# A change to a kernel

A Trainium2 kernel in raw Bass. Each change is traced through the code before it is run; then its result is given, and at the end why.

## The inputs

From the reference program:

~~~python
D_MODEL = 1024
BATCH = 1
SEQ = 256
DEPTH = 2
GRID_W = 64
CTX_LEN = 256
EPS = 1e-6
N_MOD = 6
DN_QK_HEADS = 8
DN_V_HEADS = 16
DN_HEAD_DIM = 128
DN_REP = DN_V_HEADS // DN_QK_HEADS
DN_KEY_W = DN_QK_HEADS * DN_HEAD_DIM
DN_VAL_W = DN_V_HEADS * DN_HEAD_DIM
DN_CONV_W = 2 * DN_KEY_W + DN_VAL_W
DN_IN_W = DN_CONV_W + DN_VAL_W + 4 * DN_V_HEADS
DN_CONV = 5
DN_CHUNK = 64
ATT_Q_HEADS = 8
ATT_KV_HEADS = 2
ATT_GROUP = ATT_Q_HEADS // ATT_KV_HEADS
ATT_HEAD_DIM = 128
ATT_Q_W = ATT_Q_HEADS * ATT_HEAD_DIM
ATT_KV_W = ATT_KV_HEADS * ATT_HEAD_DIM
ATT_IN_W = ATT_Q_W + 2 * ATT_KV_W
ATT_BLOCK = 128
ROPE_THETA = 10000.0
PEER_HEADS = 8
PEER_N_KEYS = 128
PEER_N_EXPERTS = PEER_N_KEYS * PEER_N_KEYS
PEER_QUERY_DIM = 256
PEER_HALF = PEER_QUERY_DIM // 2
PEER_TOPK = 16
PEER_TOKEN_BLOCK = 128
N_DN_LAYERS = (DEPTH + 1) // 2
N_ATT_LAYERS = DEPTH // 2
N_EVEN = (DEPTH + 1) // 2
N_ODD = DEPTH // 2
A_GROUPS = 4
A_CHUNK = 128
A_WIDTH = D_MODEL // 2
B_HEADS = 8
D_FF = 2816
def setup_inputs(seed=0):
    out = dict(first_inputs(seed))
    for name, value in second_inputs(seed + 1).items():
        if name != "x":
            out[name + "_2"] = value
    return out
def setup_inputs(seed=0):
    import zlib
    import numpy as np
    out = dict(_drawn_inputs(seed))
    spreads = {}
    factors = {'norm1_g': 5.161,
     'norm2_g': 4.017,
     'dn_norm_g': 6.973,
     'att_qn_g': 8.0,
     'att_kn_g': 8.0,
     'ev_q_norm_2': 8.0,
     'ev_k_norm_2': 8.0,
     'ev_v_norm_2': 3.838,
     'od_a_re_2': 64.0,
     'od_a_im_2': 18.418,
     'od_log_dt_2': 20.508,
     'od_b_re_2': 31.416,
     'od_b_im_2': 30.04,
     'od_c_re_2': 31.424,
     'od_c_im_2': 31.088,
     'ffn_conv_b_2': 3.439}
    for name, (base, spread) in spreads.items():
        noise = np.random.default_rng([zlib.crc32(name.encode()), seed]).standard_normal(out[name].shape)
        drawn = base * np.exp(spread * noise) if base else spread * noise
        out[name] = jnp.asarray(drawn.astype(out[name].dtype))
    for name, factor in factors.items():
        out[name] = (out[name] * factor).astype(out[name].dtype)
    return out
~~~

## The kernel

This version passes the check below. Parts that the changes do not touch are left out, as marked.

~~~python
import itertools
from contextlib import ExitStack
import numpy as np
import concourse.bass as bass
import concourse.mybir as mybir
F32 = mybir.dt.float32
BF16 = mybir.dt.bfloat16
U32 = mybir.dt.uint32
ALU = mybir.AluOpType
ACT = mybir.ActivationFunctionType
AX = mybir.AxisListType.X
MUL, ADD, SUB = ALU.mult, ALU.add, ALU.subtract
LEVELS = [1, 2, 4, 8, 16]
NEG = -1.0e30
def constants():
    i = np.arange(128)
    r, c = i[:, None], i[None, :]
    parts = {
        "ident": r == c, "le": r <= c, "gt": r > c, "ge": r >= c, "lt": r < c,
        "mid0": (r <= c) * 1.0 - (r < 64), "mid1": (r >= c) * 1.0 - (r >= 64), "ones": np.ones((128, 128)), "iota": np.broadcast_to(c[:, 0:16], (128, 16)),
# ... lines 21 to 83 left out
class Kit:
    def __init__(self, nc, ins, out, ctx):
# ... lines 86 to 88 left out
        psum = ctx.enter_context(nc.psum_tensor("psum", [128, 8, 512], F32))
        self.banks = [psum[:, b, :] for b in range(8)]
# ... lines 91 to 95 left out
        self.cv = self.tensor("consts", self.nconst)
# ... lines 97 to 120 left out
    def const(self, name, a=0, n=None):
        o, w = self.off[name]
        return self.cv[:, o + a:o + (w if n is None else a + n)]
# ... lines 124 to 129 left out
class Stage:
    def __init__(self, k, name):
        self.k, self.name = k, name
        self.P, self.V, self.S, self.G = (k.count(f"{n}_{name}") for n in ("pe", "dve", "act", "pool"))
        self.before = k.stages[-1] if k.stages else None
# ... lines 135 to 157 left out
    def turn(self, e, out, in_):
        n = in_.shape[0]
        return e.transpose(out, in_, self.k.const("ident")[0:n, 0:n])
# ... lines 161 to 163 left out
class TokenProj:
    def __init__(self, st, name, hT, KC, W, N, ntile, done, banks=None, base=0):
        self.st, self.name, self.hT, self.KC, self.W, self.N = st, name, hT, KC, W, N
        self.ntile, self.done, self.base = ntile, done, base
        self.banks = list(range(8)) if banks is None else banks
# ... lines 169 to 179 left out
    def pe(self, e, first=0):
        ring, P, nb = self.st.k.ring, self.st.P, len(self.banks)
        for n0, nw in self.cols()[first:]:
# ... lines 183 to 201 left out
    def __init__(self, st, name, hT, KC, W, N, nt, done, banks, base=0):
        self.st, self.name, self.hT, self.KC, self.W, self.N = st, name, hT, KC, W, N
        self.nt, self.done, self.banks, self.base = nt, done, banks, base
# ... lines 205 to 229 left out
class Norm:
# ... lines 231 to 244 left out
        st, S = self.st, self.st.S
# ... lines 246 to 255 left out
        st, S = self.st, self.st.S
# ... lines 257 to 301 left out
    def pe_busy(self, e):
        for _ in range(self.BUSY):
            self.st.turn(e, self.st.k.banks[3][:, 0:128], self.st.k.const("ident"))
# ... lines 305 to 317 left out
class Turn:
    def __init__(self, st, name, pieces, banks=(0, 1, 2, 3)):
        self.st, self.name, self.banks = st, name, banks
# ... lines 321 to 333 left out
    def pe(self, e):
        for g, (src, dst, m, marks) in enumerate(self.groups):
# ... lines 336 to 356 left out
class Begin(Stage):
# ... lines 358 to 362 left out
    def pool(self, e):
        k, i = self.k, self.k.i
        e.memset(k.warm[0], 1.0).then_inc(*self.G.up())
        e.dma_start(k.cv, i["consts"][:, 0:k.nconst]).then_inc(*self.lc.up("c"))
        for name, d in (("ctx", 0), ("x", 2)):
            e.dma_start(k.X[:, d:d + 2, :], i[name][0].rearrange("(t p) d -> p t d", p=128)).then_inc(*self.lx.up())
    def sp(self, e):
        i = self.k.i
        for n, (name, l) in enumerate(VECS):
# ... lines 372 to 395 left out
class Ada(Stage):
# ... lines 397 to 408 left out
    def act(self, e):
        self.enter(e)
        e.wait_ge(*self.V.at("zero"))
        for v, name in enumerate((("c", 0), ("c_ctx", None))):
# ... lines 413 to 431 left out
    def pe_turn(self, e, n):
        e.wait_ge(*self.V.at(("row", n)))
        for c in range(4):
            q, o = n * 4 + c, n * 512 + c * 128
            m = e.matmul(self.k.banks[3][:, 2 * q:2 * q + 2], self.rows[:, o:o + 128], self.k.const("sel32")[:, 0:2], start=True, stop=True)
# ... lines 437 to 454 left out
class DeltaNet(Stage):
# ... lines 456 to 573 left out
    def sp_rows(self, e, half, i, ch):
# ... lines 575 to 581 left out
        for b, r in enumerate(self.quarters()):
# ... lines 583 to 598 left out
    def sp_late(self, e, half, j):
        for l, n in self.LATE[half][j:j + 2]:
            ada_rows(self.k, e, self.aring, "late", l, n)
    def pool_bias(self, e, half, m):
        for j, (l, n) in enumerate(self.LATE[half][4 * m:4 * m + 4]):
            e.dma_start(self.gb[m % 2][32 * j:32 * j + 2, :], self.k.i["ada_b"][l][512 * n:512 * n + 512].partition_broadcast(2),
                        ).then_inc(*self.l_gb[m % 2].up(("b", half, m)))
    def pool_store(self, e, half, m):
        e.wait_ge(*self.V.at(("fin", half, m)))
        for j, (l, n) in enumerate(self.LATE[half][4 * m:4 * m + 4]):
# ... lines 609 to 635 left out
    def pool(self, e):
# ... lines 637 to 648 left out
        for half in range(2):
# ... lines 650 to 656 left out
            for n, v in enumerate((1, 0)):
# ... lines 658 to 660 left out
    def pe(self, e):
# ... lines 662 to 681 left out
        for half in range(2):
# ... lines 683 to 686 left out
            for j, (kind, c, n) in enumerate(self.jobs(half)):
# ... lines 688 to 693 left out
                for q in range(8):
                    m = e.matmul(self.job_bank(j), w[:, q, j % 2 * 128:(j % 2 + 1) * 128], self.hT[:, q, :], start=q == 0, stop=q == 7)
                    if q == 7:
                        m.then_inc(*P.up(("cv", half, j)))
# ... lines 698 to 726 left out
            self.z[half].pe(e, 1)
            for q in range(2):
                e.wait_ge(*self.V.at(("zg", half, 3 - q, 512)))
            for t in range(4):
                for h0 in (0, 4):
                    b = t * 2 + h0 // 4
                    if b < 4:
                        e.wait_ge(*self.S.at(("z", half, b, 512)))
                    for h in range(4):
                        m = self.turn(e, k.banks[b][:, h * 128:(h + 1) * 128], self.O[:, t, h0 + h, :])
                    m.then_inc(*P.up(("oT", half, t, h0)))
            e.wait_ge(*self.S.at(("oT", half)))
            e.wait_ge(*self.V.at(("oT", half)))
            for k0 in range(0, 8, 2):
                key = ("dn", "out", half, k0)
                e.wait_ge(*ring.ready(key))
                w = ring.buf(key).rearrange("p (k n) -> p k n", k=2)
                for t in range(4):
                    for nh in range(2):
                        for q in range(2):
                            m = e.matmul(k.banks[t * 2 + nh], self.oT[:, k0 + q, t * 128:(t + 1) * 128],
                                         w[:, q, nh * 512:(nh + 1) * 512], start=k0 + q == 0, stop=k0 + q == 7)
                        m.then_inc(*P.up(("y", half, t, nh)))
                ring.free(key, P)
    def pe_gates(self, e):
        e.wait_ge(*self.l_lev.at("l"))
        e.wait_ge(*self.V.at("gsum"))
        for t in range(4):
            m = e.matmul(self.k.banks[5][:, t * 64:(t + 1) * 64], self.gsum[:, t * 128:(t + 1) * 128], self.id64,
                         start=True, stop=True)
        m.then_inc(*self.P.up("gt"))
    def pe_late(self, e, half, j):
        if j and j % 4 == 0:
            e.wait_ge(*self.V.at(("fin", half, j // 4 - 1)))
        elif j:
            e.wait_ge(*self.V.at(("arow", half, j - 1)))
        elif half:
            e.wait_ge(*self.V.at("cols0"))
        l, n = self.LATE[half][j]
        pe_ada_rows(self, e, self.aring, "late", l, n, self.k.banks[3], ("arow", half, j))
    def pe_mod(self, e, half, j):
        b = self.k.banks[3]
        if j and j % 4 == 0 and j <= len(self.LATE[half]):
            e.wait_ge(*self.V.at(("arow", half, j - 1)))
            for q in range(4):
                m = e.matmul(b[32 * q:32 * q + 32, :], self.k.const("sel32"), self.arows[q], start=True, stop=True,
                             tile_position=(0, 32 * q))
            m.then_inc(*self.P.up(("fin", half, j // 4 - 1)))
        if half and j == 0:
            e.wait_ge(*self.l_crow.at("c0"))
            self.turn(e, b[:, 0:32], self.crow[0:32, :]).then_inc(*self.P.up("cols0"))
        if half and j == 13:
            e.wait_ge(*self.l_crow.at("c1"))
            e.wait_ge(*self.V.at(("fin", 1, 2)))
            self.turn(e, b[:, 0:64], self.crow[0:64, :]).then_inc(*self.P.up("cols1"))
    def pe_rows(self, e, half, j):
        if half == 0 and j == 1:
            e.wait_ge(*self.V.at("gate"))
        e.wait_ge(*self.S.at(("silu", half, j)))
        if half == 0 and j == 10:
            e.wait_ge(*self.V.at("gcr"))
        if j == 15:
            e.wait_ge(*self.V.at((half, 0, self.chains[1], "DTq")))
        elif j >= 12:
            e.wait_ge(*self.S.at(("rows", half, j - 1)))
        elif j == 11:
            e.wait_ge(*self.S.at(("evac", half, 11)))
        elif j >= 4:
            e.wait_ge(*self.S.at(("rows", half, j - 2 if j == 10 else j - 4)))
        kind, c, n = self.jobs(half)[j]
        src = self.qT[:, n, :] if kind == "q" else self.cvs[j % 2]
        for t in range(4):
            m = self.turn(e, self.row_bank(j)[:, t * 128:(t + 1) * 128], src[:, t * 128:(t + 1) * 128])
        m.then_inc(*self.P.up(("rw", half, j)))
    def pe_keys(self, e, half, n):
        e.wait_ge(*self.V.at(("kts", half)))
        e.wait_ge(*self.S.at(("rows", half, (10, 9, 6, 7)[n])))
        for t in range(4):
            m = self.turn(e, self.k.banks[4 + n][:, t * 128:(t + 1) * 128], self.kt[:, t, n, :])
        m.then_inc(*self.P.up(("kT", half, n)))
# ... lines 807 to 817 stand in the diff
        self.enter(e)
        self.norm.act_features(e)
        e.wait_ge(*self.l_alog.at("l"))
        e.activation(self.rows[:, 0, :], self.rows[:, 0, :], ACT.Exp, bias=0.0, scale=1.0).then_inc(*S.up("alog"))
        e.wait_ge(*self.V.at("dt"))
        e.activation(self.sp_, self.g, ACT.Abs, bias=0.0, scale=1.0).then_inc(*S.up())
        e.wait_ge(*S.now())
        e.activation(self.sp_, self.sp_, ACT.Exp, bias=0.0, scale=-1.0).then_inc(*S.up("sp1"))
        e.wait_ge(*self.V.at("sp2"))
        e.activation(self.sp_, self.sp_, ACT.Ln, bias=0.0, scale=1.0).then_inc(*S.up("sp3"))
        e.wait_ge(*self.V.at("g"))
        for n in range(4):
            e.activation(self.be[:, n], self.gates[:, n, :, 0:16], ACT.Sigmoid, bias=0.0, scale=1.0).then_inc(*S.up("be"))
        for half in range(2):
            if half:
                self.meet(e, S, "half")
            turns = self.in_turns(self.act_chain, e, half)
            for j, (kind, c, n) in enumerate(self.jobs(half)):
                if j:
                    self.act_rows(e, half, j - 1)
                if j == 10:
                    for m in range(2):
                        e.wait_ge(*self.V.at(("ssr", half, m)))
                        ss = (self.ssq, self.ssk)[m]
                        e.activation(ss, ss, ACT.Sqrt, bias=0.0, scale=1.0).then_inc(*S.up(("ssd", half, m)))
                if j in (11, 12):
                    h = 3 if j == 11 else 1
                    e.wait_ge(*self.P.at(("kT", half, h)))
                    e.activation(self.kT[:, h, :], k.banks[4 + h], ACT.Copy, bias=0.0, scale=1.0).then_inc(*S.up(("kTe", half, h)))
                if half == 0 and j == 8:
                    e.wait_ge(*self.P.at("sums"))
                    bv = k.banks[6].rearrange("p (n d w h) -> p n d w h", n=4, d=2, w=4)
                    for t in range(4):
                        for w, dst in enumerate((self.egc, self.erl, self.egl)):
                            e.activation(dst[:, t], bv[:, t, :, w, :], ACT.Exp, bias=0.0, scale=1.0).then_inc(*S.up("sums"))
                    for dst, sign in ((self.gcs, 1.0), (self.ngc, -1.0)):
                        for t in range(4):
                            e.activation(dst[:, t], bv[:, t, :, 3, :], ACT.Copy, bias=0.0, scale=sign).then_inc(*S.up("gcs"))
                e.wait_ge(*self.P.at(("cv", half, j)))
                e.wait_ge(*(self.V.at(("conv", half, j - 2)) if j >= 2 else self.V.at(("pads", half))))
                e.activation(self.pads[j % 2][:, :, 2:258], self.job_bank(j).rearrange("p (s t) -> p s t", s=2), ACT.Copy,
                             bias=0.0, scale=1.0).then_inc(*S.up(("evac", half, j)))
                first = self.chains
                early = j - self.EARLY + 1
                if early == 0:
                    self.act_decay(e, half, 0, first[1], "D")
                if early in (0, 1, 2, 3):
                    next(turns)
                    next(turns)
                if early == 0:
                    for ch in first[0:2]:
                        self.act_decay(e, half, 0, ch, "DT")
                e.wait_ge(*self.V.at(("conv", half, j)))
                dst = self.qT[:, n, :] if kind == "q" else self.cvs[j % 2]
                e.activation(dst, self.cvs[j % 2], ACT.Silu, bias=0.0, scale=1.0).then_inc(*S.up(("silu", half, j)))
                if early == -1:
                    self.act_decay(e, half, 0, first[0], "D")
                elif early == 2:
                    e.wait_ge(*k.gates[half].at("all"))
                    for ch in first[2:4]:
                        for name in ("D", "DT"):
                            self.act_decay(e, half, 0, ch, name)
                if early in (0, 1, 2):
                    next(turns)
                    next(turns)
            for _ in range(3):
                next(turns)
            self.act_rows(e, half, 15)
            for _ in turns:
                pass
            self.meet(e, S, ("chain", half))
            e.wait_ge(*self.V.at(("om", half)))
            e.activation(self.st, self.st, ACT.Sqrt, bias=0.0, scale=1.0).then_inc(*S.up(("osd", half)))
            for n0 in (0, 512):
                for t in range(4):
                    q = t % 2
                    e.wait_ge(*self.z[half].mark(t, n0))
                    g = n0 // 512 * 4 + t - 2
                    if g >= 0:
                        e.wait_ge(*self.V.at(("zg", half, g % 4, g // 4 * 512)))
# ... lines 898 to 904 left out
        S = self.S
# ... lines 906 to 919 left out
    def dve(self, e):
# ... lines 921 to 929 left out
        e.wait_ge(*self.P.at("gt"))
# ... lines 931 to 942 left out
        for half in range(2):
# ... lines 944 to 948 left out
            for j, (kind, c, n) in enumerate(self.jobs(half)):
# ... lines 950 to 990 left out
            e.tensor_scalar(self.st, self.st, 1.0 / 128, 1e-06, MUL, ADD).then_inc(*V.up(("om", half)))
            e.wait_ge(*self.S.at(("osd", half)))
            e.reciprocal(self.st, self.st).then_inc(*V.up())
            e.wait_ge(*V.now())
            for t in range(4):
                e.tensor_tensor(O[:, t], O[:, t], self.st[:, t, :].unsqueeze(2).to_broadcast([128, 8, 128]), MUL,
                                ).then_inc(*V.up(("unit", half)))
            e.wait_ge(*V.now())
            for n0 in (0, 512):
                for t in range(4):
                    q = t % 2
                    ov = O[:, t].rearrange("p h d -> p (h d)")[:, n0:n0 + 512]
                    e.wait_ge(*self.S.at(("z", half, t, n0)))
                    e.tensor_tensor(ov, ov, self.zs[:, q * 512:q * 512 + 512], MUL).then_inc(*V.up(("zg", half, t, n0)))
            for t in range(4):
                e.wait_ge(*self.P.at(("oT", half, t, 0)))
                e.tensor_scalar(self.oT[:, 0:4, t * 128:(t + 1) * 128], k.banks[t * 2].rearrange("p (h n) -> p h n", h=4),
                                k.vc[:, 88:89], None, MUL).then_inc(*V.up(("oT", half)))
            for t in range(4):
                e.wait_ge(*self.l_gs.at((half, 1)))
                for nh in range(2):
                    x = k.X[:, t, nh * 512:(nh + 1) * 512]
                    e.wait_ge(*self.P.at(("y", half, t, nh)))
                    e.wait_ge(*V.now())
                    e.tensor_tensor(self.scr, k.banks[t * 2 + nh], self.gs[t // 2][:, nh * 512:(nh + 1) * 512], MUL).then_inc(*V.up())
                    e.wait_ge(*V.now())
                    e.tensor_tensor(x, x, self.scr, ADD).then_inc(*V.up())
    def place(self, half, ch, i):
        hg, d = ch
        n = ((0, 1, 2, 3) if d == 0 else (1, 0, 3, 2))[i]
        return n, slice(n * 128, (n + 1) * 128), half * 8 + hg * 4
    def near(self):
        out = []
        for other in range(2):
            for b in range(4):
                c = b ^ other
                out.append((slice(32 * b, 32 * b + 32), slice(32 * c, 32 * c + 32), slice(32 * other, 32 * other + 32)))
        for a in range(2):
            out.append((slice(64 * a, 64 * a + 64), slice(64 - 64 * a, 128 - 64 * a), slice(64, 128)))
        return out
    def corners(self, l, d):
        s = 1 << l
        out = []
        for b in range(0, 128, 2 * s):
            low, high = slice(b, b + s), slice(b + s, b + 2 * s)
            out.append((high, low) if d == 0 else (low, high))
        return out
    def quarters(self):
        return [slice(32 * b, 32 * b + 32) for b in range(4)]
    def masks(self, d):
        return [self.k.const(n) for n in (("le", "gt") if d == 0 else ("ge", "lt"))]
    def two(self, ch):
        b = 2 * (ch[0] * 2 + ch[1])
        return self.k.banks[b], self.k.banks[b + 1]
    PHASES, LAG = 24, 12
    def in_turns(self, program, e, half, behind=()):
        first, second = (program(e, half, self.chains[a:a + 2]) for a in (0, 2))
        behind = iter(behind)
        for n in range(4 * self.PHASES + self.LAG):
            if n < 4 * self.PHASES:
                next(first)
            if n >= self.LAG:
                next(second)
            if n > 4 * self.PHASES:
                next(behind, None)
            yield
    def pe_z_first(self, e, half):
        ring, P, z = self.k.ring, self.P, self.z[half]
        e.wait_ge(*self.V.at((half, 3, self.chains[0], "S")))
        e.wait_ge(*self.V.at((half, 3, self.chains[1], "S")))
        for k0 in (0, 4):
            key = (self.name, z.name, 0, k0)
            e.wait_ge(*ring.ready(key))
            w = ring.buf(key).rearrange("p (k n) -> p k n", k=4)
            for t in range(4):
                for q in range(4):
                    m = e.matmul(z.bank(t, 0), self.hT[:, k0 + q, t * 128:(t + 1) * 128], w[:, q, :], start=k0 + q == 0,
                                 stop=k0 + q == 7)
                    if q == 1:
                        yield
# ... lines 1071 to 1076 stand in the diff
        late = pair[0] != self.chains[0]
        for i in range(4):
            first = i == 0
            key = lambda name, ch: (half, i, ch, name)
            for ch in pair:
                n = self.place(half, ch, i)[0]
                bv = self.two(ch)[0][:, 0:256].rearrange("p (q n) -> p q n", q=2)
                if not first:
                    e.wait_ge(*V.at((half, i - 1, ch, "S")))
                elif late:
                    e.wait_ge(*S.at(("rows", half, 14) if ch[1] else ("evac", half, 14)))
                else:
                    e.wait_ge(*S.at(("kTe", half, 1)))
                    e.wait_ge(*V.at(("kTe", half, 0)))
                if i % 2 == 0:
                    for rows, cols, at in self.near():
                        for q in range(2):
                            kq = self.kT[:, ch[0] * 2 + q, n * 128:(n + 1) * 128]
                            m = e.matmul(bv[rows, q, at], kq[:, rows], kq[:, cols], start=True, stop=True, tile_position=(0, rows.start))
                    m.then_inc(*P.up(key("kk", ch)))
                yield
            for ch in pair:
                b1, tok = self.two(ch)[1], self.place(half, ch, i)[1]
                if not first:
                    e.wait_ge(*V.at((half, i - 1, ch, "O")))
                elif late:
                    e.wait_ge(*S.at(("evac", half, 15)))
                    e.wait_ge(*V.at("cols1" if half else ("fin", 0, 1)))
                for q in range(2):
                    m = e.matmul(b1[:, q * 128:(q + 1) * 128], self.kT[:, ch[0] * 2 + q, tok], self.qT[:, ch[0] * 2 + q, tok],
                                 start=True, stop=True)
                m.then_inc(*P.up(key("qk", ch)))
            yield
            for l in range(1, 5):
                for ch in pair:
                    Tc, Pc, Dc, Xc = self.small[ch]
                    X = wide(self.two(ch)[0][:, 256:384])
                    e.wait_ge(*G.at(key(f"lev{l}", ch)))
                    e.wait_ge(*V.at(key(f"P{l - 1}", ch)))
                    for h in range(4):
                        for r in self.quarters():
# ... lines 1118 to 1123 stand in the diff
                    Y = wide(self.two(ch)[0][:, 384:512])
                    e.wait_ge(*S.at(key(f"X{l}", ch)))
                    e.wait_ge(*V.at(key(f"T{l - 1}", ch)))
                    for h in range(4):
# ... lines 1128 to 1133 stand in the diff
                St, tok = self.bufs[ch][7].rearrange("p h n -> p (h n)"), self.place(half, ch, i)[1]
                e.wait_ge(*V.at(key("DTq", ch)))
                for q in range(2):
                    m = e.matmul(b1[:, q * 256:(q + 1) * 256], self.kT[:, ch[0] * 2 + q, tok], St[:, q * 256:(q + 1) * 256],
                                 start=True, stop=True)
                m.then_inc(*P.up(key("kS", ch)))
            yield
            for ch in pair:
                e.wait_ge(*V.at(key("P4", ch)))
                e.wait_ge(*V.at(key("Dk", ch)))
            for h in range(4):
                for ch in pair:
                    D, Pc, X = self.bufs[ch][1], self.small[ch][1], wide(self.two(ch)[0][:, 256:384])
                    for src, dst in self.corners(5, ch[1]):
                        m = e.matmul(X[dst, h, :], D[src, h, 32:64], Pc[src, h, :], start=True, stop=True,
# ... lines 1149 to 1154 stand in the diff
                e.wait_ge(*V.at(key("T4", ch)))
            for h in range(4):
                for ch in pair:
                    Tc, Xc, Y = self.small[ch][0], self.small[ch][3], wide(self.two(ch)[0][:, 384:512])
                    for src, dst in self.corners(5, ch[1]):
                        m = e.matmul(Y[dst, h, :], Tc[dst, h, :], Xc[dst, h, :], start=True, stop=True,
# ... lines 1161 to 1166 stand in the diff
                e.wait_ge(*G.at(key("px", ch)))
            for h in range(4):
                for ch in pair:
                    (src, dst), = self.corners(6, ch[1])
                    Pm, b0 = self.bufs[ch][4], self.two(ch)[0]
                    m = e.matmul(wide(b0[:, 256:512])[dst, h, :], Pm[dst, h, dst], self.k.const("ident")[dst, dst], start=True, stop=True,
                                 tile_position=(dst.start, dst.start))
                    if h == 3:
                        m.then_inc(*P.up(key("T5", ch)))
            yield
            for ch in pair:
                e.wait_ge(*P.at(key("T5", ch)))
            for h in range(4):
                for ch in pair:
                    (src, dst), = self.corners(6, ch[1])
                    D, Pm, b0 = self.bufs[ch][1], self.bufs[ch][4], self.two(ch)[0]
                    m = e.matmul(wide(b0[:, 0:256])[dst, h, :], D[src, h, 64:128], Pm[src, h, src], start=True, stop=True,
                                 tile_position=(src.start, dst.start))
                    if h == 3:
                        m.then_inc(*P.up(key("X6", ch)))
            yield
            for ch in pair:
                e.wait_ge(*S.at(key("X6", ch)))
            for h in range(4):
                for ch in pair:
                    (src, dst), = self.corners(6, ch[1])
                    T, X, b0 = *self.turned(ch), self.two(ch)[0]
                    m = e.matmul(wide(b0[:, 0:256])[dst, h, :], T[dst, h, :], X[dst, h, :], start=True, stop=True,
                                 tile_position=(dst.start, dst.start))
                    if h == 3:
                        m.then_inc(*P.up(key("Y6", ch)))
            yield
            for ch in pair:
                Pm, M1 = self.bufs[ch][4], self.bv[ch] if first else self.bufs[ch][6]
                b1 = self.two(ch)[1]
                if first:
                    e.wait_ge(*G.at(key("bv", ch)))
                    e.wait_ge(*V.at(key("DTq", ch)))
                    e.wait_ge(*S.at(("rows", half, 15)))
                else:
                    e.wait_ge(*V.at(key("vb", ch)))
                e.wait_ge(*S.at(key("P6", ch)))
                for h in range(4):
                    m = e.matmul(b1[:, h * 128:(h + 1) * 128], Pm[:, h, :], M1[:, h, :], start=True, stop=True)
                m.then_inc(*P.up(key("vn", ch)))
                yield
            for ch in pair if not first else ():
                b0, tok = self.two(ch)[0], self.place(half, ch, i)[1]
                Sv = self.bufs[ch][7].rearrange("p h n -> p (h n)")
                for q in range(2):
                    m = e.matmul(b0[:, q * 256:(q + 1) * 256], self.qT[:, ch[0] * 2 + q, tok], Sv[:, q * 256:(q + 1) * 256],
                                 start=True, stop=True)
                m.then_inc(*P.up(key("qS", ch)))
            yield
            for ch in pair:
                DT, T, b1 = self.bufs[ch][2], self.bufs[ch][3], self.two(ch)[1]
                e.wait_ge(*S.at(key("vn", ch)))
                for h in range(4):
                    m = e.matmul(b1[:, h * 128:(h + 1) * 128], DT[:, h, :], T[:, h, :], start=True, stop=True)
                m.then_inc(*P.up(key("o", ch)))
                yield
            for ch in pair:
                D, T, b0 = self.bufs[ch][1], self.bufs[ch][3], self.two(ch)[0]
                e.wait_ge(*G.at(key("kr", ch)))
                e.wait_ge(*V.at(key("O", ch)))
                for h in range(4):
                    m = e.matmul(b0[:, h * 128:(h + 1) * 128], D[:, h, :], T[:, h, :], start=True, stop=True)
                m.then_inc(*P.up(key("S", ch)))
                yield
    def keys(self, half, i, ch):
        return self.kk[ch[0], self.place(half, ch, i)[0]].rearrange("p (q n) -> p q n", q=2)
    def keys_mark(self, half, i, ch):
        return self.S.at((half, i - 1, (ch[0], 1 - ch[1]), "kk") if i % 2 else (half, i, ch, "kk"))
    def turned(self, ch):
        return [self.bufs[ch][n].rearrange("p h n -> p (h n)")[:, a:a + 256].rearrange("p (h n) -> p h n", h=4)
                for n, a in ((3, 0), (5, 128))]
    def act_near(self, e, half, i, ch):
        n, tok, h0 = self.place(half, ch, i)
        near, plain = self.decay_in(i, ch)
        e.wait_ge(*self.l_rb[ch].at((half, i)))
# ... lines 1247 to 1257 left out
    def act_chain(self, e, half, pair):
        P, V, S, G = self.P, self.V, self.S, self.G
        wide = lambda a: a.rearrange("p (h n) -> p h n", h=4)
        for i in range(4):
            first = i == 0
            key = lambda name, ch: (half, i, ch, name)
            for ch in pair:
                if not first:
                    self.act_decay(e, half, i, ch, "D")
                if i % 2 == 0:
# ... lines 1268 to 1271 left out
                    e.activation(self.keys(half, i, ch), self.two(ch)[0][:, 0:256].rearrange("p (q n) -> p q n", q=2), ACT.Copy, bias=0.0,
                                 scale=1.0).then_inc(*S.up(key("kk", ch)))
                yield
            for ch in pair if not first else ():
                self.act_decay(e, half, i, ch, "DT")
            yield
            for l in range(1, 5):
                for ch in pair:
                    e.wait_ge(*P.at(key(f"X{l}", ch)))
                    e.activation(self.small[ch][3], wide(self.two(ch)[0][:, 256:384]), ACT.Copy, bias=0.0,
# ... lines 1282 to 1285 left out
            for ch in pair:
                e.wait_ge(*P.at(key("X5", ch)))
                for src, dst in self.corners(5, ch[1]):
                    e.activation(self.small[ch][3][dst], wide(self.two(ch)[0][:, 256:384])[dst], ACT.Copy, bias=0.0,
                                 scale=1.0).then_inc(*S.up(key("X5", ch)))
            yield
            for ch in pair:
                e.wait_ge(*P.at(key("Y5", ch)))
                for src, dst in self.corners(5, ch[1]):
                    e.activation(self.bufs[ch][4][dst, :, src], wide(self.two(ch)[0][:, 384:512])[dst], ACT.Copy, bias=0.0,
# ... lines 1296 to 1298 left out
            for ch in pair:
# ... lines 1300 to 1302 left out
                e.activation(T[dst], wide(self.two(ch)[0][:, 256:512])[dst], ACT.Copy, bias=0.0, scale=1.0).then_inc(*S.up())
                e.activation(X[dst], wide(self.two(ch)[0][:, 0:256])[dst], ACT.Copy, bias=0.0, scale=1.0).then_inc(*S.up(key("X6", ch)))
            yield
            for ch in pair:
                (src, dst), = self.corners(6, ch[1])
                e.wait_ge(*P.at(key("Y6", ch)))
                e.activation(self.bufs[ch][4][dst, :, src], wide(self.two(ch)[0][:, 0:256])[dst], ACT.Copy, bias=0.0,
                             scale=-1.0).then_inc(*S.up(key("P6", ch)))
            yield
            for ch in pair:
                e.wait_ge(*P.at(key("vn", ch)))
                e.activation(self.bufs[ch][3], wide(self.two(ch)[1]), ACT.Copy, bias=0.0, scale=1.0).then_inc(*S.up(key("vn", ch)))
# ... lines 1315 to 1321 left out
    def pool_chain(self, e, half, pair):
        P, V, S, G = self.P, self.V, self.S, self.G
        rep = lambda a: a.unsqueeze(1).to_broadcast([128, 4, 128])
        four = lambda a: a.rearrange("p (h r) n -> p h r n", h=2)
        late = pair[0] != self.chains[0]
        for i in range(4):
            first = i == 0
# ... lines 1329 to 1331 left out
            for ch in pair if first else ():
# ... lines 1333 to 1351 left out
            for ch in self.chains[2:4]:
                if first and not late:
# ... lines 1354 to 1356 left out
            for ch in pair if first else ():
                e.wait_ge(*S.at(("rows", half, 15 if late else 11)))
                self.pool_values(e, half, 0, ch)
            yield
            for ch in pair:
                Pm, Pc = self.bufs[ch][4], self.small[ch][1]
                e.wait_ge(*V.at(key("P4", ch)))
                if first:
# ... lines 1365 to 1420 left out
    def dve_keys(self, e, half, j):
        V, S = self.V, self.S
        if j == 9:
            e.wait_ge(*S.at(("rows", half, 7)))
            for n, ss in enumerate((self.ssq, self.ssk)):
                e.tensor_scalar(ss, ss, 1e-06, None, ADD).then_inc(*V.up(("ssr", half, n)))
        elif j == 10:
            for n, ss in enumerate((self.ssq, self.ssk)):
# ... lines 1429 to 1444 left out
    def dve_chain(self, e, half, pair):
        P, V, S, G = self.P, self.V, self.S, self.G
        rep = lambda a: a.unsqueeze(1).to_broadcast([128, 4, 128])
        both = lambda a: a.rearrange("p (h n) -> p h n", h=2).unsqueeze(2).to_broadcast([128, 2, 2, 128])
        four = lambda a: a.rearrange("p (h r) n -> p h r n", h=2)
        v4 = lambda b: b.rearrange("p (h n) -> p h n", h=4)
        for i in range(4):
            first, fresh = i == 0, i in (0, 2)
# ... lines 1453 to 1457 left out
            for ch in pair:
# ... lines 1459 to 1463 left out
                if not first:
# ... lines 1465 to 1471 left out
                e.tensor_tensor(Tc, self.k.const("id32").unsqueeze(1).to_broadcast([128, 4, 32]), Tc, SUB).then_inc(*V.up(key("T0", ch)))
# ... lines 1473 to 1476 left out
            for l in range(1, 5):
                yield
                for ch in pair:
                    Tc, Pc, Dc, Xc = self.small[ch]
                    e.wait_ge(*P.at(key(f"Y{l}", ch)))
                    e.tensor_tensor(Pc, Pc, v4(self.two(ch)[0][:, 384:512]), SUB).then_inc(*V.up(key(f"P{l}", ch)))
# ... lines 1483 to 1489 left out
                else:
# ... lines 1491 to 1493 left out
                    e.tensor_tensor(four(DT), four(DT), both(self.two(ch)[1][:, 0:256]), MUL).then_inc(*V.up(key("DTq", ch)))
                yield
            yield
            if not first:
                for ch in pair:
                    M1 = self.bufs[ch][6]
                    e.wait_ge(*P.at(key("kS", ch)))
                    e.tensor_tensor(M1, v4(self.two(ch)[1]), col(self.beg, ch), MUL).then_inc(*V.up())
# ... lines 1502 to 1512 left out
            for ch in pair:
                gL = self.bufs[ch][0]
                b0, b1 = self.two(ch)
                n = self.place(half, ch, i)[0]
                Ov = self.O[:, n, ch[0] * 4:ch[0] * 4 + 4, :]
                if not first:
# ... lines 1519 to 1533 left out
            for ch in pair:
                St = self.bufs[ch][7]
                b0 = self.two(ch)[0]
                e.wait_ge(*P.at(key("S", ch)))
                if first:
                    e.tensor_copy(St, v4(b0)).then_inc(*V.up(key("S", ch)))
# ... lines 1540 to 1542 left out
                    e.tensor_tensor(St, St, v4(b0), ADD).then_inc(*V.up(key("S", ch)))
# ... lines 1544 to 1549 left out
        st, S = self.st, self.st.S
# ... lines 1551 to 1563 left out
        st, S = self.st, self.st.S
# ... lines 1565 to 1615 left out
class Peer(Stage):
    NS, ND = 8, 8
    def __init__(self, k, l, tiles, name):
# ... lines 1619 to 1637 left out
        self.a, self.ge, self.cf = ([k.al(16) for _ in range(2)] for _ in range(3))
# ... lines 1639 to 1685 left out
        k, P, V, S = self.k, self.P, self.V, self.S
# ... lines 1687 to 1723 left out
        k, P, V, S = self.k, self.P, self.V, self.S
# ... lines 1725 to 1764 left out
        k, P, V, S = self.k, self.P, self.V, self.S
# ... lines 1766 to 1782 left out
    def act(self, e):
        k, P, V, S = self.k, self.P, self.V, self.S
# ... lines 1785 to 1800 left out
        for u in range(self.units):
            steps = self.act_steps(u)
            for q in range(8):
# ... lines 1804 to 1806 left out
                e.activation(self.ge[u % 2][:, 2 * q:2 * q + 2], self.a[u % 2][:, 2 * q:2 * q + 2], ACT.Gelu, bias=0.0,
                             scale=1.0).then_inc(*S.up(("gelu", u, q)))
                e.wait_ge(*V.at(("cf", u, q)))
                for s in (2 * q, 2 * q + 1):
# ... lines 1811 to 1813 left out
                    e.activation(self.diag[g % self.ND], k.const("ident"), ACT.Copy, bias=0.0,
# ... lines 1815 to 1827 left out
        k, P, S = self.k, self.P, self.S
# ... lines 1829 to 1870 left out
    def dve(self, e):
        k, P, V, S = self.k, self.P, self.V, self.S
# ... lines 1873 to 1877 left out
        for _ in self.dve_choose(e, 0):
# ... lines 1879 to 1881 left out
        for _ in self.dve_choose(e, 1):
            pass
        ahead = self.ahead.dve(e) if self.ahead else iter(())
        for u in range(self.units):
            t = u // 8
            if u == 0:
                steps = self.late(self.dve_choose(e, 2), 2)
# ... lines 1889 to 1903 left out
    def late(self, steps, n):
        for _ in range(n):
# ... lines 1906 to 1916 left out
    def dve_coef(self, e, u, q):
        V, S, c = self.V, self.S, slice(2 * q, 2 * q + 2)
# ... lines 1919 to 1925 left out
        e.scalar_tensor_tensor(self.cf[u % 2][:, c], self.lg[u % 4][:, c], self.sm[u % 4], self.ge[u % 2][:, c], MUL, MUL,
# ... lines 1927 to 1952 left out
    def dve_choose(self, e, u):
        P, V, S = self.P, self.V, self.S
# ... lines 1955 to 1977 left out
        e.tensor_tensor(self.eq, self.pf.unsqueeze(3).to_broadcast([128, 2, 16, 16]),
                        self.k.const("iota")[:, 0:16].unsqueeze(1).unsqueeze(1).to_broadcast([128, 2, 16, 16]), ALU.is_equal).then_inc(*V.up())
# ... lines 1980 to 2013 left out
        st, P, V, S = self.st, self.st.P, self.st.V, self.st.S
# ... lines 2015 to 2038 left out
        st, P, V, S = self.st, self.st.P, self.st.V, self.st.S
# ... lines 2040 to 2056 left out
        st, P, V, S = self.st, self.st.P, self.st.V, self.st.S
# ... lines 2058 to 2074 left out
class AttendAhead:
    RUN = {28: {s: 1 for s in range(4, 16)}, **{u: {s: 1 for s in range(16)} for u in (29, 30, 31)}}
    PE = {18: {6: 1, 8: 1, 10: 1, 12: 1}, **{u: {1: 1, 4: 1, 7: 1, 10: 1, 13: 1} for u in range(20, 24)}, 24: {1: 1, 4: 1, 7: 1, 10: 1},
          25: {4: 2, 9: 2, 13: 1, 14: 1}, 26: {6: 1, 8: 1, 10: 1, 12: 1}, 27: {15: 1}, **RUN}
# ... lines 2079 to 2084 left out
    def __init__(self, st):
# ... lines 2086 to 2108 left out
        self.lt = k.lane("att_tables_landed")
# ... lines 2110 to 2116 left out
    def pool(self, e):
        k = self.st.k
        e.wait_ge(*self.st.P.at(("s", len(self.st.jobs) - 1)))
        e.dma_start(self.gq, k.i["att_qn_g"][0].partition_broadcast(128)).then_inc(*self.lt.up())
        e.dma_start(self.gk, k.i["att_kn_g"][0].partition_broadcast(128)).then_inc(*self.lt.up())
        o = k.off["cos"][0]
        e.dma_start(self.cs, k.i["consts"][:, o:o + 256]).then_inc(*self.lt.up("t"))
    def pe(self, e):
        st, k = self.st, self.st.k
        P, V, S, ring = st.P, st.V, st.S, k.ring
# ... lines 2127 to 2218 left out
        P, V, S = st.P, st.V, st.S
# ... lines 2220 to 2299 left out
        S = self.st.S
# ... lines 2301 to 2306 left out
    def dve(self, e):
        st, k = self.st, self.st.k
        P, V, S = st.P, st.V, st.S
# ... lines 2310 to 2340 left out
        e.wait_ge(*self.lt.at("t"))
# ... lines 2342 to 2423 left out
class Attention(Stage):
# ... lines 2425 to 2458 left out
    def pe(self, e):
        k, P, V, S, a = self.k, self.P, self.V, self.S, self.ahead
        self.enter(e)
        for _ in range(Norm.BUSY):
            self.turn(e, k.banks[3][:, 0:128], k.const("ident"))
# ... lines 2464 to 2511 left out
        k, P, V, S = self.k, self.P, self.V, self.S
# ... lines 2513 to 2547 left out
        k, P, V, S, a = self.k, self.P, self.V, self.S, self.ahead
# ... lines 2549 to 2605 left out
class FinalNorm(Stage):
    def __init__(self, k):
        super().__init__(k, "fin")
        self.g, self.sq, self.st = k.al(1024), k.al(1024), k.al(2)
        self.lt = k.lane("final_g_landed")
    def pool(self, e):
        self.enter(e)
        e.dma_start(self.g, self.k.i["final_g"].partition_broadcast(128)).then_inc(*self.lt.up("g"))
# ... lines 2614 to 2616 left out
        S = self.S
# ... lines 2618 to 2624 left out
    def dve(self, e):
        self.enter(e)
        V = self.V
        e.wait_ge(*self.lt.at("g"))
# ... lines 2629 to 2636 left out
class EvenMixer(Stage):
    def __init__(self, k):
# ... lines 2639 to 2657 left out
        P, V, S = self.P, self.V, self.S
# ... lines 2659 to 2670 left out
        self.lt, self.ls = k.lane("ev_tables_landed"), k.lane("ev_sel_landed")
# ... lines 2672 to 2674 left out
    def pool(self, e):
        k = self.k
        self.enter(e)
        for dst, src in ((self.vg, "ev_v_norm_2"), (self.qg, "ev_q_norm_2"), (self.kg, "ev_k_norm_2"), (self.fb, "ev_b_fgate_2")):
            e.dma_start(dst, k.i[src][0].partition_broadcast(128)).then_inc(*self.lt.up())
        e.dma_start(self.ws, k.i["ev_w_spatial_2"][0].rearrange("g t s -> t g s")).then_inc(*self.lt.up())
        co = k.off["causal"][0]
        e.dma_start(self.causal, k.i["consts"][:, co:co + 512].rearrange("p (a b) -> p a b", a=2)).then_inc(*self.lt.up("t"))
# ... lines 2683 to 2694 left out
    def pe(self, e):
        k, P, V, S = self.k, self.P, self.V, self.S
# ... lines 2697 to 2703 left out
        e.wait_ge(*self.lt.at("t"))
# ... lines 2705 to 2718 left out
        e.matmul(b[:, 0:8], k.const("le"), self.lf[:, 0, :], start=True, stop=True)
        e.matmul(b[:, 8:16], k.const("ones"), self.lf[:, 0, :], start=True, stop=False)
        e.matmul(b[:, 8:16], k.const("le"), self.lf[:, 1, :], start=False, stop=True).then_inc(*P.up("c8"))
# ... lines 2722 to 2745 left out
        S, V = self.S, self.V
# ... lines 2747 to 2764 left out
    def dve(self, e):
        k, P, V, S = self.k, self.P, self.V, self.S
# ... lines 2767 to 2769 left out
        e.wait_ge(*self.lt.at("t"))
# ... lines 2771 to 2794 left out
        e.tensor_tensor(self.wT, k.banks[0].rearrange("p (g t) -> p g t", g=4),
                        k.const("le").unsqueeze(1).to_broadcast([128, 4, 128]), MUL).then_inc(*V.up("ws"))
# ... lines 2797 to 2835 left out
class Tables:
# ... lines 2837 to 2886 left out
        for _ in range(10):
# ... lines 2888 to 2893 left out
        st, S, V = self.st, self.st.S, self.st.V
# ... lines 2895 to 2907 left out
    def dve(self, e):
        st, S, V, P, k = self.st, self.st.S, self.st.V, self.st.P, self.st.k
# ... lines 2910 to 2960 left out
        pm = k.const("par")
        t16 = self.t16
        e.wait_ge(*self.l2.at("l"))
        for n, (a, c, op) in enumerate(((self.bre, self.bim, SUB), (self.bim, self.bre, ADD))):
# ... lines 2965 to 3023 left out
class Ffn(Stage):
    def __init__(self, k, l):
# ... lines 3026 to 3041 left out
        self.lt = k.lane(f"ffn_conv{l}_landed")
# ... lines 3043 to 3047 left out
    def pool(self, e):
        k, l = self.k, self.l
        self.enter(e)
        e.dma_start(self.cr[0:44, 0:3, :], k.i["ffn_conv_w_2"][l].rearrange("t (c p) -> c t p", p=128)).then_inc(*self.lt.up())
        e.dma_start(self.cr[0:44, 3, :], k.i["ffn_conv_b_2"][l].rearrange("(c p) -> c p", p=128)).then_inc(*self.lt.up("t"))
# ... lines 3053 to 3058 left out
    def pe(self, e):
        k, P, V, S = self.k, self.P, self.V, self.S
        self.enter(e)
        self.norm.pe(e)
        e.wait_ge(*self.lt.at("t"))
# ... lines 3064 to 3080 left out
        k, V, S = self.k, self.V, self.S
# ... lines 3082 to 3095 left out
        k, P, V, S = self.k, self.P, self.V, self.S
# ... lines 3097 to 3119 left out
        for _ in steps:
# ... lines 3121 to 3126 left out
class Ple(Stage):
    def __init__(self, k, l):
# ... lines 3129 to 3132 left out
        one = k.const("ones")[:, 0:8]
# ... lines 3134 to 3136 left out
        self.gt = [k.al(512) for _ in range(2)]
        V, S = self.V, self.S
        self.p, self.lt = k.embed
# ... lines 3140 to 3145 left out
    def pe(self, e):
        self.enter(e)
        e.wait_ge(*self.lt.at("p"))
# ... lines 3149 to 3158 left out
    def act(self, e):
        S = self.S
# ... lines 3161 to 3163 left out
        for n0 in (0, 512):
            for t in range(2):
# ... lines 3166 to 3168 left out
                e.activation(self.gt[t], self.gp.bank(t, n0), ACT.Sigmoid, bias=0.0, scale=1.0).then_inc(*S.up(("g", t, n0)))
    def dve(self, e):
# ... lines 3171 to 3180 left out
        for n0 in (0, 512):
            for t in range(2):
                x = k.X[:, t + 2, n0:n0 + 512]
                e.wait_ge(*self.S.at(("g", t, n0)))
                e.tensor_tensor(self.gt[t], self.gt[t], self.pr[:, t, n0:n0 + 512], MUL).then_inc(*V.up(("g", t, n0)))
                e.wait_ge(*V.now())
                e.tensor_tensor(x, x, self.gt[t], ADD).then_inc(*V.up(("g", t, n0)))
class S5(Stage):
# ... lines 3189 to 3203 left out
        V, S = self.V, self.S
# ... lines 3205 to 3220 left out
        k, T, P, V, S, G = self.k, self.k.tables, self.P, self.V, self.S, self.G
# ... lines 3222 to 3237 left out
    def pe_sums(self, e, j):
        V, ident = self.V, self.k.const("ident")
# ... lines 3240 to 3243 left out
        for n, sign in enumerate((ident, self.nid)):
            o = b[:, n * 256:(n + 1) * 256]
            e.matmul(o, ident, A[:, n, :], start=True, stop=False)
            m = e.matmul(o, sign, B[:, 1 - n, :], start=False, stop=True)
        m.then_inc(*self.P.up(("sum", j)))
    def pe_y(self, e, p):
# ... lines 3250 to 3255 left out
        for n, (rows, state, part) in enumerate(((T.CT[0], self.xr, 0), (T.CT[1], self.xr, 1), (T.CT[1], self.xi, 0),
# ... lines 3257 to 3262 left out
    def act(self, e):
        V, S = self.V, self.S
# ... lines 3265 to 3268 left out
        e.activation(self.nid, self.k.const("ident"), ACT.Copy, bias=0.0, scale=-1.0).then_inc(*S.up())
# ... lines 3270 to 3278 left out
    def pool(self, e):
        T, V, P, G = self.k.tables, self.V, self.P, self.G
        self.enter(e)
        for i in range(32):
# ... lines 3283 to 3285 left out
            e.tensor_tensor(self.xr[i % 8], self.w2[i % 4], self.two(T.Er[:, i, :]), MUL).then_inc(*G.up())
            e.tensor_tensor(self.xi[i % 8], self.w2[i % 4], self.two(T.Ei[:, i, :]), MUL).then_inc(*G.up(("x", i)))
    def two(self, a):
        return a.unsqueeze(1).to_broadcast([128, 2, 256])
    def dve(self, e):
        k, T, P, V, S, G = self.k, self.k.tables, self.P, self.V, self.S, self.G
        self.enter(e)
        self.norm.dve(e)
        for j in range(34):
            if j < 32:
# ... lines 3296 to 3300 left out
                e.tensor_tensor(A, bv, self.two(T.Er[:, j, :]), MUL).then_inc(*V.up())
                e.tensor_tensor(B, bv, self.two(T.Ei[:, j, :]), MUL).then_inc(*V.up(("drive", j)))
# ... lines 3303 to 3323 left out
        k, V, S = self.k, self.V, self.S
# ... lines 3325 to 3411 left out
~~~

## The check

Each version is built for the chip and then run in the instruction-level simulator with its race detector on. The run must end, and the outputs must be finite and agree with the reference within bounds. A version can fail by a data race, a semaphore race, a deadlock, NaN or inf, wrong values, a read of memory that it has not written, or a refusal by the build. The simulator fills memory that was never written with NaN and refuses most reads of bytes that still belong to an earlier tile.

## Change 1, to the kernel above

~~~diff
--- before.py
+++ after.py
@@ -807,11 +807,10 @@
     def pe_sums(self, e):
         e.wait_ge(*self.V.at("g"))
         e.wait_ge(*self.S.at(("rows", 0, 6)))
-        for n in range(4):
-            for d in range(2):
-                for w, name in enumerate((("le", "ge")[d], ("gt", "lt")[d], "ones", ("mid0", "mid1")[d])):
-                    q = ((n * 2 + d) * 4 + w) * 16
-                    m = e.matmul(self.k.banks[6][:, q:q + 16], self.k.const(name), self.g[:, n, d, :], start=True, stop=True)
+        out = self.k.banks[6].rearrange("p (n d w h) -> p n d w h", n=4, d=2, w=4)
+        for d in range(2):
+            for w, name in enumerate((("le", "ge")[d], ("gt", "lt")[d], "ones", ("mid0", "mid1")[d])):
+                m = e.matmul(out[:, :, d, w, :], self.k.const(name), self.g[:, :, d, :], start=True, stop=True)
         m.then_inc(*self.P.up("sums"))
     def act(self, e):
         k, S = self.k, self.S
@@ -1071,6 +1070,9 @@
                 m.then_inc(*P.up((z.name, t, 0) if k0 else None))
                 yield
             ring.free(key, P)
+    def pe_fill(self, e, ch, times=1):
+        for _ in range(times):
+            e.matmul(self.two(ch)[0][:, 0:256], self.k.const("ident"), self.k.cv[:, 0:256], start=True, stop=True)
     def pe_chain(self, e, half, pair):
         P, V, S, G = self.P, self.V, self.S, self.G
         wide = lambda a: a.rearrange("p (h n) -> p h n", h=4)
@@ -1118,6 +1120,8 @@
                             m = e.matmul(X[r, h, :], self.blocks[ch][r, l - 1, h, :], Pc[r, h, :], start=True, stop=True,
                                          tile_position=(r.start, r.start))
                     m.then_inc(*P.up(key(f"X{l}", ch)))
+                if l == 1:
+                    self.pe_fill(e, pair[1])
                 yield
                 for ch in pair:
                     Tc, Pc, Dc, Xc = self.small[ch]
@@ -1128,6 +1132,8 @@
                         for r in self.quarters():
                             m = e.matmul(Y[r, h, :], Tc[r, h, :], Xc[r, h, :], start=True, stop=True, tile_position=(r.start, r.start))
                     m.then_inc(*P.up(key(f"Y{l}", ch)))
+                if l == 1:
+                    self.pe_fill(e, pair[1])
                 yield
             for ch in pair if not first else ():
                 b1 = self.two(ch)[1]
@@ -1149,6 +1155,7 @@
                                      tile_position=(src.start, dst.start))
                     if h == 3:
                         m.then_inc(*P.up(key("X5", ch)))
+            self.pe_fill(e, pair[1], 1 + i % 2)
             yield
             for ch in pair:
                 e.wait_ge(*S.at(key("X5", ch)))
@@ -1161,6 +1168,7 @@
                                      tile_position=(dst.start, dst.start))
                     if h == 3:
                         m.then_inc(*P.up(key("Y5", ch)))
+            self.pe_fill(e, pair[1], 1 + i % 2)
             yield
             for ch in pair:
                 e.wait_ge(*S.at(key("P5", ch)))
~~~

### Trace

1. The hunks, in order.
- `pe_sums`: 32 matmuls of 16 columns become 8 matmuls with output `out[:, :, d, w, :]` in bank 6 and moving operand `self.g[:, :, d, :]`. The waits and the mark `"sums"` stay.
- New `pe_fill`: a matmul of `ident` against `cv[:, 0:256]` into `two(ch)[0][:, 0:256]`, with no wait and no increment.
- One fill on `pair[1]` after the X1 matmuls and one after the Y1 matmuls.
- `1 + i % 2` fills on `pair[1]` after X5 and after Y5.

2. `pe_sums` indices. The view is n=4, d=2, w=4, so h = 512/32 = 16. The column of (n, d, w, h) is n·128 + d·64 + w·16 + h, which equals the old `q = ((n * 2 + d) * 4 + w) * 16` plus h. For d=0, w=0 the output covers 0:16, 128:144, 256:272, 384:400. For d=1, w=3 it covers 112:128 through 496:512. The moving operand is [128, 4, 16], paired with the same n. The output has 64 columns and lies within one bank. Every matmul has `start=True, stop=True`, so clearing the written-bits loses no partial sum. ACT reads `bv[:, t, :, w, :]` with the same layout. The increment is on the last matmul, and the Trainium skill page "PSUM — Partial Sum Buffer" states that matmuls start and complete in program order. The same page describes strided outputs as setting bits only on the columns they address, so the form runs. The number of increments is unchanged at one.

3. Legality of the fill. The stationary operand is fp32 [128,128] in SBUF, the moving operand is fp32 [128,256] in SBUF, and the output is 256 fp32 columns of one bank. `cv` is loaded in `Begin.pool` by `dma_start(k.cv, ...)`. Its first part is `ident`, followed by `le`, so columns 0:256 are written, finite data that PE already reads in `pe_sums`.

4. The bank. `two` gives `b = 2 * (ch[0] * 2 + ch[1])`, so b0 is bank 0, 2, 4 or 6, one per chain. Its columns are 0:256 (kk, later X6 and Y6), 256:384 (X), 384:512 (Y), 256:512 (T5), and the whole bank for qS and S. The fill writes 0:256 on all 128 partitions, so it touches all four quadrants.

5. First fill, i=0. Question: is kk of `pair[1]` copied out before the fill overwrites it? For even i, PE writes `bv[rows, q, at]` and increments `"kk"`. ACT then copies `self.two(ch)[0][:, 0:256]` into `self.keys` and increments `S.up(key("kk", ch))`. The fill follows the waits on G `lev1` and V `P0`. The lines of the DVE and Pool chains that tie these marks to `keys_mark` are left out. In the passing code PE already writes X1 into this bank after only these waits, while kk is read from it. For odd i kk is not written, and the previous reader is the DVE `S` update, closed by `e.wait_ge(*V.at((half, i - 1, ch, "S")))`. The overwrite of kk is not shown by the printed lines.

6. The same fill against the X1 reader. The PE order is: X1 matmuls for `pair[0]` with their increment, X1 matmuls for `pair[1]` with `m.then_inc(*P.up(key(f"X{l}", ch)))`, then the fill into `pair[1]`'s b0. ACT does `e.wait_ge(*P.at(key(f"X{l}", ch)))` and then reads `wide(self.two(ch)[0][:, 256:384])`. That wait is met by the last X1 matmul, which comes before the fill. The fill has no increment and no wait. So nothing orders the ACT read of columns 256:384 against the PE write of columns 0:256 in the same bank, on all four quadrants. The bytes are disjoint. The PSUM page says that two engines on one bank × quadrant collide even at disjoint columns, raising `PSUM_COLLISION`, and that guarding must go by bank rather than by address. This is an unordered pair in the first chunk of the first pair.

7. Does the passing code separate such accesses, or does it tolerate them? In the base, Y_l waits `S.at(key(f"X{l}", ch))` before writing the bank that ACT reads. X_{l} waits `V.at(key(f"P{l - 1}", ch))`, the DVE read of Y. X6 waits only `P.at(key("T5", ch))`, and ACT reads T and X together afterwards under a wait that is left out. Y6 waits `S.at(key("X6", ch))`. Each PE write into b0 is therefore held behind the last reader of that bank, whatever the columns. The fill is the only printed write into b0 without such a guard.

8. Second fill, after Y1. DVE waits `P.at(key(f"Y{l}", ch))` and reads `v4(self.two(ch)[0][:, 384:512])` in `tensor_tensor(Pc, Pc, ..., SUB)`. The fill is issued directly after the Y1 increment of `pair[1]`. A PE write to 0:256 and a DVE read of 384:512 in one bank are again unordered.

9. Fills after X5 and Y5. ACT reads `[:, 256:384])[dst]` after `P.at(key("X5", ch))`, and `[:, 384:512])[dst]` after `P.at(key("Y5", ch))`. `corners(5, d)` gives dst 32:64 and 96:128 for d=0, and 0:32 and 64:96 for d=1. The fill covers those quadrants too. There is one fill at i=0 and 2, and two fills at i=1 and 3, which lengthens the overlap. The same conflict recurs through i=3 of half 1.

10. Values, with the collision set aside. The fill's `start=True` clears the bank's bits, not its data, so X and Y stay readable. All later matmuls of the chain into b0 use `start=True`, so no accumulation group of the chain is broken. X6 overwrites `[dst]` of 0:256 after the fills in PE order, and ACT reads only `[dst]`. qS and S overwrite the whole bank. The fill data never reaches an output.

11. Neighbours on PE. The quartered X and Y matmuls use row tiles `(r.start, r.start)`, and a full-array fill follows them into the same bank. The base waits on `P.at(key("T5", ch))` between two PE writes to b0, which suggests that PE-to-PE writes across row tiles are also guarded. The fill has no such wait, a second possible bank conflict of the same class.

12. Semaphores. No increment, wait or `yield` is added or removed, so the `PHASES` count and all marks are unchanged. There is no deadlock and no semaphore race.

13. Forecast. The `pe_sums` rewrite keeps the layout and is legal. The fill is the fault: it writes `pair[1]`'s bank with no order against the ACT read of X1, then against the DVE read of Y1 and the ACT reads of X5 and Y5. The missing order holds on every schedule, and it is first met at i=0, l=1 of half 0. The expected failure is a PSUM bank conflict reported as a data race. A pass would need a detector that compares bytes only, since the columns are disjoint.

Verdict before the run: it fails with a data race (chance of passing: 33 in 100).

### Result

The version failed with a data race.

~~~text
PsumBankConflict: PSUM bank conflict (core 0): Activation READ(psum) and the earlier PE WRITE(psum) both use PSUM bank 6, partitions 0-31, and nothing orders them: the earlier instruction is PE instruction #433 and engine Activation is only synchronized with PE instructions through #432.
Prior Instruction I-1301 :  PE Matmult out=[dt.float32@psum_set+3072:[[4096, 128], [1, 256]]] in=[dt.float32@consts_set:[[1108, 128], [1, 256]], dt.float32@consts_set:[[1108, 128], [1, 128]]] start_tensor_calc=True stop_tensor_calc=True tile_size=(128, 128) tile_position=(0, 0) 
Current Instruction I-25861 : ACT Activation wait:S[pe_dn]>=67 out=[dt.float32@arena_set+35040:[[41500, 128], [1, 128]]] in=[dt.float32@psum_set+3328:[[4096, 128], [1, 128]], 0, 1, 0] func=ActivationFunctionType.Copy  update:S[act_dn]++1
~~~

## Trying a fix

Step 6 found it: PE #433 is the fill at psum offset 3072 (bank 6, columns 0:256), Activation reads offset 3328, and its wait reaches only #432. Steps 8 and 9 name the other three places. Each fill must precede the marked matmuls, behind their waits.

~~~diff
--- before.py
+++ after.py
@@ -1116,4 +1116,6 @@
                     e.wait_ge(*G.at(key(f"lev{l}", ch)))
                     e.wait_ge(*V.at(key(f"P{l - 1}", ch)))
+                    if l == 1 and ch == pair[1]:
+                        self.pe_fill(e, ch)
                     for h in range(4):
                         for r in self.quarters():
@@ -1121,6 +1123,4 @@
                                          tile_position=(r.start, r.start))
                     m.then_inc(*P.up(key(f"X{l}", ch)))
-                if l == 1:
-                    self.pe_fill(e, pair[1])
                 yield
                 for ch in pair:
@@ -1129,10 +1129,10 @@
                     e.wait_ge(*S.at(key(f"X{l}", ch)))
                     e.wait_ge(*V.at(key(f"T{l - 1}", ch)))
+                    if l == 1 and ch == pair[1]:
+                        self.pe_fill(e, ch)
                     for h in range(4):
                         for r in self.quarters():
                             m = e.matmul(Y[r, h, :], Tc[r, h, :], Xc[r, h, :], start=True, stop=True, tile_position=(r.start, r.start))
                     m.then_inc(*P.up(key(f"Y{l}", ch)))
-                if l == 1:
-                    self.pe_fill(e, pair[1])
                 yield
             for ch in pair if not first else ():
@@ -1148,4 +1148,5 @@
                 e.wait_ge(*V.at(key("P4", ch)))
                 e.wait_ge(*V.at(key("Dk", ch)))
+            self.pe_fill(e, pair[1], 1 + i % 2)
             for h in range(4):
                 for ch in pair:
@@ -1156,9 +1157,9 @@
                     if h == 3:
                         m.then_inc(*P.up(key("X5", ch)))
-            self.pe_fill(e, pair[1], 1 + i % 2)
             yield
             for ch in pair:
                 e.wait_ge(*S.at(key("X5", ch)))
                 e.wait_ge(*V.at(key("T4", ch)))
+            self.pe_fill(e, pair[1], 1 + i % 2)
             for h in range(4):
                 for ch in pair:
@@ -1169,5 +1170,4 @@
                     if h == 3:
                         m.then_inc(*P.up(key("Y5", ch)))
-            self.pe_fill(e, pair[1], 1 + i % 2)
             yield
             for ch in pair:
~~~

Each fill now follows the waits that clear the bank's earlier readers and precedes the matmul whose increment releases the next reader, so both sides are ordered. Marks, yields and fill counts stay the same. The remaining risk is a full-array write followed directly by row-tiled writes into one bank; the failing run met the opposite order without complaint. No live data lies in columns 0:256 there, so a pass is likely. Chance of passing: 86 in 100.

The patched version passed the check.

The run confirms that a fill behind its waits and ahead of the marked matmuls satisfies the bank check at all four places; the patched version was not run on a chip. It cures the fault and keeps every fill, but gives up overlap: no fill can run beside the read of its own bank that follows X1, Y1, X5 or Y5. The "must" before the patch is too strong: a fill left behind the marked matmuls could instead carry their increment, or wait for the reader. That "No live data lies in columns 0:256" before X1 rests on left-out lines for the kk copy. No hunk was tested alone.

## Why change 1 failed

The Trainium skill page "PSUM — Partial Sum Buffer" decides the case: two engines on one bank × quadrant must be ordered, even at disjoint columns. In the base, as far as its lines are printed, the increment that released a reader sat on the last PE write into the bank, and the next PE write waited for that reader. A chip can be harmed where the two accesses overlap in time: the page states that such an overlap raises `PSUM_COLLISION` and that colliding readers mostly get wrong data.

The trace in hindsight. Step 6 decided it. Step 9 swapped the slices: `corners(5, d)` appends `(high, low)` for d=0, so dst is 0:32 and 64:96 for d=0, and 32:64 and 96:128 for d=1. Its conclusion stands, since the fill covers all four quadrants. Step 3 overstated one point: of columns 0:256, `pe_sums` reads `le` but not `ident`, which other PE lines read.

The order that step 5 left open, the fill after the kk copy, raised no complaint in the patched version, though the lines that give it are left out. Step 7 leaned on a left-out wait before the ACT reads of T and X. The doubt in step 13 is settled: for two engines in PSUM the detector goes by bank and quadrant, even where the bytes are disjoint.

The conflicts of steps 8 and 9 were not reported, since the message names one pair; the patched version moves those fills too. Step 11's doubt is not borne out by the check: the failing run met a full-array fill directly after row-tiled writes into one bank without complaint before it stopped, and the patched version passes with the reverse order. It keeps the `pe_sums` rewrite of step 2.

To carry over. When a filler matmul is added, list every ACT or DVE read or write in the PSUM bank and quadrants it writes, not only in its columns. Check that each such access is ordered with the filler, for example by waiting on a completion increment of the filler or of a later matmul, or by being waited for before the filler.
